# Completion semaphores for the Pool-queue moves of the last two FFN hidden pairs

A Trainium2 kernel in raw Bass, reviewed for correctness before it was run.

## The reference

~~~python
import jax, jax.numpy as jnp
from jax import lax
import numpy as np
D_MODEL = 1024
BATCH = 1
SEQ = 256
DEPTH = 2
CHUNK = 64
HEAD_DIM = 64
ROPE_THETA = 10000.0
NORM_EPS = 1e-6
A_GROUPS = 4
A_WIDTH = A_GROUPS * HEAD_DIM
A_BLOCK = 128
B_Q_HEADS = 8
B_KV_HEADS = 2
B_WINDOW = 128
B_WIN_CHUNKS = B_WINDOW // CHUNK
C_HEADS = 4
C_LATENT = 128
C_IDX_HEADS = 4
C_IDX_DIM = 64
C_TOPK_MAX = 256
C_Q_BLOCK = 128
D_GROUPS = 4
D_GROUP_DIM = 64
D_WIDTH = D_GROUPS * D_GROUP_DIM
D_POOL_SIZES = (2, 4, 8, 16)
N_BRANCH = 4
FFN_HIDDEN = ((-(-8 * D_MODEL // 3) + 255) // 256) * 256
IN_SIZES = (
    2 * A_WIDTH,
    B_Q_HEADS * HEAD_DIM,
    B_KV_HEADS * HEAD_DIM,
    B_KV_HEADS * HEAD_DIM,
    C_HEADS * HEAD_DIM,
    C_LATENT,
    C_IDX_HEADS * C_IDX_DIM,
    C_IDX_DIM,
    C_IDX_HEADS,
    D_WIDTH,
    N_BRANCH * D_MODEL,
)
IN_WIDTH = int(sum(IN_SIZES))
kernel_name = 'hybrid_gated_streaming_block'
def _split(t, sizes):
    idx = np.cumsum(sizes)[:-1].tolist()
    return jnp.split(t, idx, axis=-1)
def _rms_norm(x, g):
    xf = x.astype(jnp.float32)
    y = xf * lax.rsqrt(jnp.mean(xf * xf, axis=-1, keepdims=True) + NORM_EPS)
    return (y * g.astype(jnp.float32)).astype(x.dtype)
def _rope_tables(positions):
    inv_freq = ROPE_THETA ** (-jnp.arange(0, HEAD_DIM, 2, dtype=jnp.float32) / HEAD_DIM)
    ang = positions.astype(jnp.float32)[..., None] * inv_freq
    return jnp.cos(ang), jnp.sin(ang)
def _apply_rope(x, cos, sin):
    half = x.shape[-1] // 2
    xf = x.astype(jnp.float32)
    c = cos[:, :, None, :]
    s = sin[:, :, None, :]
    x1, x2 = xf[..., :half], xf[..., half:]
    return jnp.concatenate([x1 * c - x2 * s, x2 * c + x1 * s], axis=-1).astype(x.dtype)
def _gmlp_mixer(za, v_gain, w_spatial, b_spatial):
    Bsz, S, _ = za.shape
    u, v = jnp.split(za, 2, axis=-1)
    v = _rms_norm(v, v_gain)
    vb = v.reshape(Bsz, S // A_BLOCK, A_BLOCK, A_GROUPS, HEAD_DIM)
    i = np.arange(A_BLOCK)
    mask = (i[:, None] // CHUNK >= i[None, :] // CHUNK).astype(np.float32)
    w = w_spatial * jnp.asarray(mask, dtype=w_spatial.dtype)
    s = jnp.einsum('gij,bnjgc->bnigc', w, vb) + b_spatial.T[None, None, :, :, None]
    return u * s.reshape(Bsz, S, A_WIDTH)
def _swa_sink_mixer(q, k, v, q_gain, k_gain, sinks, cos, sin):
    Bsz, S = q.shape[:2]
    dt = q.dtype
    n_chunks = S // CHUNK
    groups = B_Q_HEADS // B_KV_HEADS
    q = _apply_rope(_rms_norm(q, q_gain), cos, sin)
    k = _apply_rope(_rms_norm(k, k_gain), cos, sin)
    qc = q.reshape(Bsz, n_chunks, CHUNK, B_KV_HEADS, groups, HEAD_DIM)
    kc = k.reshape(Bsz, n_chunks, CHUNK, B_KV_HEADS, HEAD_DIM)
    vc = v.reshape(Bsz, n_chunks, CHUNK, B_KV_HEADS, HEAD_DIM)
    offsets = list(range(B_WIN_CHUNKS - 1, -1, -1))
    def band(t):
        parts = [jnp.pad(t, ((0, 0), (o, 0), (0, 0), (0, 0), (0, 0)))[:, :n_chunks] for o in offsets]
        return jnp.concatenate(parts, axis=2)
    kb, vb = band(kc), band(vc)
    slot_off = np.repeat(np.array(offsets), CHUNK)
    valid = jnp.asarray(np.arange(n_chunks)[:, None] >= slot_off[None, :])
    scores = jnp.einsum('bcqhgd,bckhd->bchgqk', qc, kb).astype(jnp.float32) * (HEAD_DIM ** -0.5)
    scores = jnp.where(valid[None, :, None, None, None, :], scores, -jnp.inf)
    sink = sinks.astype(jnp.float32).reshape(B_KV_HEADS, groups)[None, None, :, :, None, None]
    m = jnp.maximum(jnp.max(scores, axis=-1, keepdims=True), sink)
    p = jnp.exp(scores - m)
    probs = (p / (jnp.sum(p, axis=-1, keepdims=True) + jnp.exp(sink - m))).astype(dt)
    out = jnp.einsum('bchgqk,bckhd->bcqhgd', probs, vb)
    return out.reshape(Bsz, S, B_Q_HEADS * HEAD_DIM)
def _dsa_mixer(q, latent, qi, ki, wi, q_gain, k_gain, latent_gain, w_uk, w_uv, cos, sin):
    Bsz, S = q.shape[:2]
    dt = q.dtype
    lat = _rms_norm(latent, latent_gain)
    k = jnp.einsum('bsl,ld->bsd', lat, w_uk)
    v = jnp.einsum('bsl,ld->bsd', lat, w_uv)
    q = _apply_rope(_rms_norm(q, q_gain), cos, sin)
    k = _apply_rope(_rms_norm(k, k_gain)[:, :, None, :], cos, sin)[:, :, 0, :]
    qi = _apply_rope(qi, cos, sin)
    ki = _apply_rope(ki[:, :, None, :], cos, sin)[:, :, 0, :]
    wi = wi * (C_IDX_HEADS ** -0.5)
    topk = min(C_TOPK_MAX, S // 4)
    n_blocks = S // C_Q_BLOCK
    key_chunk = jnp.arange(S) // CHUNK
    idx_scale = C_IDX_DIM ** -0.5
    attn_scale = HEAD_DIM ** -0.5
    def to_blocks(t):
        return jnp.swapaxes(t.reshape((Bsz, n_blocks, C_Q_BLOCK) + t.shape[2:]), 0, 1)
    def one_block(args):
        qb, qib, wib, blk = args
        t_chunk = (blk * C_Q_BLOCK + jnp.arange(C_Q_BLOCK)) // CHUNK
        adm = key_chunk[None, :] <= t_chunk[:, None]
        dots = jnp.einsum('bqhd,bsd->bhqs', qib, ki).astype(jnp.float32) * idx_scale
        score = jnp.einsum('bqh,bhqs->bqs', wib.astype(jnp.float32), jax.nn.relu(dots))
        score = jnp.where(adm[None], score, -jnp.inf)
        _, idx = lax.top_k(score, topk)
        valid = key_chunk[idx] <= t_chunk[None, :, None]
        kg = jax.vmap(lambda kk, ii: kk[ii])(k, idx)
        vg = jax.vmap(lambda vv, ii: vv[ii])(v, idx)
        logits = jnp.einsum('bqhd,bqkd->bhqk', qb, kg).astype(jnp.float32) * attn_scale
        logits = jnp.where(valid[:, None], logits, -jnp.inf)
        probs = jax.nn.softmax(logits, axis=-1).astype(dt)
        return jnp.einsum('bhqk,bqkd->bqhd', probs, vg)
    blk_ids = jnp.arange(n_blocks, dtype=jnp.int32)
    out = lax.map(one_block, (to_blocks(q), to_blocks(qi), to_blocks(wi), blk_ids))
    return jnp.swapaxes(out, 0, 1).reshape(Bsz, S, C_HEADS * HEAD_DIM)
def _pool_mixer(xd, w_group, scale):
    Bsz, S, _ = xd.shape
    xf = xd.astype(jnp.float32)
    cs = jnp.pad(jnp.cumsum(xf, axis=1), ((0, 0), (1, 0), (0, 0)))
    t = jnp.arange(S)
    pooled = []
    for g, w in enumerate(D_POOL_SIZES):
        csg = cs[..., g * D_GROUP_DIM:(g + 1) * D_GROUP_DIM]
        lo = jnp.maximum(t + 1 - w, 0)
        win_sum = csg[:, 1:] - jnp.take(csg, lo, axis=1)
        cnt = jnp.minimum(t + 1, w).astype(jnp.float32)[None, :, None]
        pooled.append(win_sum / cnt)
    pooled = jnp.stack(pooled, axis=2)
    mixed = (pooled - xf.reshape(Bsz, S, D_GROUPS, D_GROUP_DIM)).astype(xd.dtype)
    y = jnp.einsum('bsgc,gcd->bsgd', mixed, w_group).reshape(Bsz, S, D_WIDTH)
    return y * scale
def _hybrid_layer(x, cos, sin, norm_mix, w_in, a_v_gain, a_w_spatial, a_b_spatial, a_w_out,
                  b_q_gain, b_k_gain, b_sinks, b_w_out, c_q_gain, c_k_gain, c_latent_gain,
                  c_w_uk, c_w_uv, c_w_out, d_w_group, d_scale, d_w_out, w_o, norm_ffn,
                  w_gate_up, w_down):
    Bsz, S, _ = x.shape
    h = _rms_norm(x, norm_mix)
    z = jnp.einsum('bsd,de->bse', h, w_in)
    za, bq, bk, bv, cq, clat, ciq, cik, ciw, zd, zg = _split(z, IN_SIZES)
    ya = _gmlp_mixer(jax.nn.gelu(za), a_v_gain, a_w_spatial, a_b_spatial)
    yb = _swa_sink_mixer(bq.reshape(Bsz, S, B_Q_HEADS, HEAD_DIM),
                         bk.reshape(Bsz, S, B_KV_HEADS, HEAD_DIM),
                         bv.reshape(Bsz, S, B_KV_HEADS, HEAD_DIM),
                         b_q_gain, b_k_gain, b_sinks, cos, sin)
    yc = _dsa_mixer(cq.reshape(Bsz, S, C_HEADS, HEAD_DIM), clat,
                    ciq.reshape(Bsz, S, C_IDX_HEADS, C_IDX_DIM), cik, ciw,
                    c_q_gain, c_k_gain, c_latent_gain, c_w_uk, c_w_uv, cos, sin)
    yd = _pool_mixer(zd, d_w_group, d_scale)
    gates = jax.nn.sigmoid(zg).reshape(Bsz, S, N_BRANCH, D_MODEL)
    merged = (gates[:, :, 0] * (ya @ a_w_out) + gates[:, :, 1] * (yb @ b_w_out)
              + gates[:, :, 2] * (yc @ c_w_out) + gates[:, :, 3] * (yd @ d_w_out))
    x = x + merged @ w_o
    h2 = _rms_norm(x, norm_ffn)
    gate, up = jnp.split(h2 @ w_gate_up, 2, axis=-1)
    return x + (jax.nn.silu(gate) * up) @ w_down
def setup_inputs(seed: int = 0) -> dict:
    key = jax.random.key(seed)
    ks = jax.random.split(key, 32)
    f32 = jnp.float32
    def nrm(k, shape, scale):
        return jax.random.normal(k, shape, f32) * scale
    def gain(k, shape):
        return 1.0 + 0.02 * jax.random.normal(k, shape, f32)
    L = DEPTH
    x = jax.random.normal(ks[0], (BATCH, SEQ, D_MODEL), f32)
    offset = jax.random.randint(ks[1], (BATCH, 1), 0, 1024, dtype=jnp.int32)
    positions = (offset + jnp.arange(SEQ, dtype=jnp.int32)[None, :]).astype(jnp.int32)
    return {
        'x': x,
        'positions': positions,
        'norm_mix': gain(ks[2], (L, D_MODEL)),
        'w_in': nrm(ks[3], (L, D_MODEL, IN_WIDTH), D_MODEL ** -0.5),
        'a_v_gain': gain(ks[4], (L, A_WIDTH)),
        'a_w_spatial': nrm(ks[5], (L, A_GROUPS, A_BLOCK, A_BLOCK), A_BLOCK ** -0.5),
        'a_b_spatial': gain(ks[6], (L, A_GROUPS, A_BLOCK)),
        'a_w_out': nrm(ks[7], (L, A_WIDTH, D_MODEL), A_WIDTH ** -0.5),
        'b_q_gain': gain(ks[8], (L, HEAD_DIM)),
        'b_k_gain': gain(ks[9], (L, HEAD_DIM)),
        'b_sinks': nrm(ks[10], (L, B_Q_HEADS), 0.5),
        'b_w_out': nrm(ks[11], (L, B_Q_HEADS * HEAD_DIM, D_MODEL), (B_Q_HEADS * HEAD_DIM) ** -0.5),
        'c_q_gain': gain(ks[12], (L, HEAD_DIM)),
        'c_k_gain': gain(ks[13], (L, HEAD_DIM)),
        'c_latent_gain': gain(ks[14], (L, C_LATENT)),
        'c_w_uk': nrm(ks[15], (L, C_LATENT, HEAD_DIM), C_LATENT ** -0.5),
        'c_w_uv': nrm(ks[16], (L, C_LATENT, HEAD_DIM), C_LATENT ** -0.5),
        'c_w_out': nrm(ks[17], (L, C_HEADS * HEAD_DIM, D_MODEL), (C_HEADS * HEAD_DIM) ** -0.5),
        'd_w_group': nrm(ks[18], (L, D_GROUPS, D_GROUP_DIM, D_GROUP_DIM), D_GROUP_DIM ** -0.5),
        'd_scale': 1.0 + 0.1 * jax.random.normal(ks[19], (L, D_WIDTH), f32),
        'd_w_out': nrm(ks[20], (L, D_WIDTH, D_MODEL), D_WIDTH ** -0.5),
        'w_o': nrm(ks[21], (L, D_MODEL, D_MODEL), D_MODEL ** -0.5),
        'norm_ffn': gain(ks[22], (L, D_MODEL)),
        'w_gate_up': nrm(ks[23], (L, D_MODEL, 2 * FFN_HIDDEN), D_MODEL ** -0.5),
        'w_down': nrm(ks[24], (L, FFN_HIDDEN, D_MODEL), FFN_HIDDEN ** -0.5),
    }
def reference(x, positions, norm_mix, w_in, a_v_gain, a_w_spatial, a_b_spatial, a_w_out,
              b_q_gain, b_k_gain, b_sinks, b_w_out, c_q_gain, c_k_gain, c_latent_gain,
              c_w_uk, c_w_uv, c_w_out, d_w_group, d_scale, d_w_out, w_o, norm_ffn,
              w_gate_up, w_down):
    cos, sin = _rope_tables(positions)
    for l in range(DEPTH):
        x = _hybrid_layer(x, cos, sin, norm_mix[l], w_in[l], a_v_gain[l], a_w_spatial[l],
                          a_b_spatial[l], a_w_out[l], b_q_gain[l], b_k_gain[l], b_sinks[l],
                          b_w_out[l], c_q_gain[l], c_k_gain[l], c_latent_gain[l], c_w_uk[l],
                          c_w_uv[l], c_w_out[l], d_w_group[l], d_scale[l], d_w_out[l], w_o[l],
                          norm_ffn[l], w_gate_up[l], w_down[l])
    return x
_drawn_inputs = setup_inputs
def setup_inputs(seed=0):
    import zlib
    import numpy as np
    out = dict(_drawn_inputs(seed))
    spreads = {}
    factors = {'a_v_gain': 5.574,
     'a_b_spatial': 5.208,
     'b_q_gain': 8.0,
     'b_k_gain': 8.0,
     'b_sinks': 8.0,
     'c_q_gain': 8.0,
     'c_k_gain': 8.0,
     'c_latent_gain': 8.0,
     'norm_ffn': 2.856}
    for name, (base, spread) in spreads.items():
        noise = np.random.default_rng([zlib.crc32(name.encode()), seed]).standard_normal(out[name].shape)
        drawn = base * np.exp(spread * noise) if base else spread * noise
        out[name] = __import__('jax').numpy.asarray(drawn.astype(out[name].dtype))
    for name, factor in factors.items():
        out[name] = (out[name] * factor).astype(out[name].dtype)
    return out
~~~

## The kernel before

This version failed with a semaphore race:

~~~text
SemaphoreRace: DVE (I-2639) waits for semaphore $175 last_moved >= 256, which can be met by Pool (I-756) (incremented it to 16), Pool (I-757) (incremented it to 32), Pool (I-758) (incremented it to 48), Pool (I-759) (incremented it to 64), Pool (I-760) (incremented it to 80), Pool (I-761) (incremented it to 96), Pool (I-762) (incremented it to 112), Pool (I-763) (incremented it to 128), Pool (I-764) (incremented it to 144), Pool (I-765) (incremented it to 160), Pool (I-766) (incremented it to 176), Pool (I-767) (incremented it to 192), Pool (I-768) (incremented it to 208), Pool (I-769) (incremented it to 224), Pool (I-770) (incremented it to 240), Pool (I-771) (incremented it to 256) and also by Pool (I-759) (incremented it to 64), Pool (I-760) (incremented it to 80), Pool (I-761) (incremented it to 96), Pool (I-762) (incremented it to 112), Pool (I-763) (incremented it to 128), Pool (I-764) (incremented it to 144), Pool (I-765) (incremented it to 160), Pool (I-766) (incremented it to 176), Pool (I-767) (incremented it to 192), Pool (I-768) (incremented it to 208), Pool (I-769) (incremented it to 224), Pool (I-770) (incremented it to 240), Pool (I-771) (incremented it to 256), Pool (I-774) (incremented it to 272), Pool (I-775) (incremented it to 288), Pool (I-776) (incremented it [cut]
~~~

Parts that the change does not touch are left out, as marked.

~~~python
from contextlib import ExitStack
import numpy as np
import concourse.bass as bass
from concourse import mybir
F32 = mybir.dt.float32
F32R = mybir.dt.float32r
I32 = mybir.dt.int32
ALU = mybir.AluOpType
ACT = mybir.ActivationFunctionType
AX_X = mybir.AxisListType.X
P = 128
D_MODEL = 1024
SEQ = 256
DEPTH = 2
CHUNK = 64
HD = 64
ROPE_THETA = 10000.0
EPS = 1e-6
A_GROUPS = 4
A_WIDTH = A_GROUPS * HD
TOPK = SEQ // 4
D_POOLS = (2, 4, 8, 16)
FFN = 2816
TB = SEQ // P
KT = D_MODEL // P
C_ZA, C_BQ, C_BK, C_BV, C_CQ, C_LAT, C_IQ, C_IK, C_IW, C_ZD, C_ZG = (
    0, 512, 1024, 1152, 1280, 1536, 1664, 1920, 1984, 1988, 2244)
IN_WIDTH = C_ZG + 4 * D_MODEL
N = 512
PIECES = 4
FC = 256
NF = FFN // FC
SCALE = HD ** -0.5
NEG = -1e30
OUTSIDE = -2e38
TAKEN = -3e38
GELU_C = 0.7978845608028654
GELU_A = 0.044715
PROJ = [("idx", C_LAT, C_ZD - C_LAT), ("kv", C_BK, N), ("bq", C_BQ, N), ("za", C_ZA, N), ("zd", C_ZD, 256)]
BRANCHES = ["A", "D", "B", "C"]
BRANCH_ID = {"A": 0, "B": 1, "C": 2, "D": 3}
OUT_K = {"A": 2, "B": 4, "C": 2, "D": 2}
PAIRS = -(-NF // 2)
def pair_of(j):
    return range(2 * j, min(2 * j + 2, NF))
LAST = PAIRS - 1
assert len(pair_of(LAST)) == 1
DOWN_LAST = [NF - 3, NF - 2, NF - 1]
def plan_units():
# ... lines 50 to 74 left out
UNITS, FIRST = plan_units()
NU = len(UNITS)
RING = 5
assert NU % RING == 0
SLOT = []
for kind, _, _, k in UNITS:
    SLOT.append(SLOT[-1] if kind == "half" and k == 1 else len(set(SLOT)))
AT = {key: SLOT[u] for key, u in FIRST.items()}
SLOTS = SLOT[-1] + 1
def dmas_of(unit):
    return 2 if unit[0] == "gu" else 1
ATTN = [("B", 0), ("B", 1), ("C", 0), ("C", 1)]
# ... lines 87 to 107 left out
PE_AT = {"latT": 5, "TI": 5, "kv": 8, "wT": 8, "TK": 8, "idx0": 11, "TQ": 11, "idx1": 13, "TC": 17, "TJ": 17,
         "spatial": 12, "mixed": 12, "yaT": 13, "ydT": 14}
S_AT = [14, 19, 23, 25]
T_AT = [17, 22, 25, 27]
Y_AT = [19, 23, 27, 28]
INDEXED_AT = (12, 15)
# ... lines 114 to 139 left out
MAIN, MAIN_PER = numbered(main_uses())
MIX, MIX_PER = numbered(mixer_uses())
NORMS = ["mix", "lat", "K0", "K1", "Q0", "Q1", "ck", "v", "ffn"]
NORM_WIDTH = {n: {"K": 6, "Q": 8}.get(n[0], 2) for n in NORMS}
PLACE_OF_GAINS = {"K": 0, "Q": 1, "J": 1}
N_PARAMS = 7
N_LATE_PARAMS = 10
POOL_IDENT = 2
POOL_ANGLES = POOL_IDENT + 1 + HD // 2
POOL_CONSTS = POOL_ANGLES + 2 + 4 * len(D_POOLS)
N_AVERAGES = 2 * len(D_POOLS) + sum(w - 1 for w in D_POOLS)
TWO_PI = (6.28125, 0.0019350051879882812, 3.019916050561733e-07)
ROUNDER = 1.5 * 2 ** 23
TURNS = (0.0, 0.25)
ANGLE_STEPS = 2 + len(TURNS) + 2 + 2 * len(TWO_PI) + 2
HALVED = 2
TOPK_AT = {13: (0, 0, 3), 15: (0, 3, 4), 16: (0, 4, 6), 17: (0, 6, 8), 18: (1, 0, 2), 20: (1, 2, 4), 21: (1, 4, 5),
           22: (1, 5, 7), 23: (1, 7, 8)}
DVE_STEPS = 116
QUARTER = 32
QUARTERS = P // QUARTER
MOVES = QUARTERS * QUARTERS
# ... lines 162 to 166 left out
def trunk_kernel(nc, x, positions, norm_mix, w_in, a_v_gain, a_w_spatial, a_b_spatial, a_w_out,
# ... lines 168 to 171 left out
    with ExitStack() as ctx:
        def sb(name, shape, dt=F32):
            return ctx.enter_context(nc.sbuf_tensor(name, shape, dt))
        def sem(name):
            return ctx.enter_context(nc.semaphore(name))
# ... lines 177 to 225 left out
        ident = sb("ident", [P, P])
        inv_freq = sb("inv_freq", [P, HD // 2])
        pos_i = sb("pos_i", [P, TB], I32)
        pos_f = sb("pos_f", [P, TB])
        act_spare = sb("act_spare", [P, 1])
        cos_t = sb("cos_t", [P, TB, 2, HD // 2])
        sin_t = sb("sin_t", [P, TB, 2, HD // 2])
        cos_g = sb("cos_g", [P, 2, TB, HD])
        sin_g = sb("sin_g", [P, 2, TB, 2, HD // 2])
        g_mix = sb("g_mix", [P, KT])
        g_ffn = sb("g_ffn", [P, KT])
        g_v = sb("g_v", [P, A_WIDTH])
        g_head = sb("g_head", [P, 4, HD])
        g_lat = sb("g_lat", [P, P])
        sinks = sb("sinks", [P, 2, 2])
        b_sp = sb("b_sp", [P, A_GROUPS])
        w_sp = sb("w_sp", [P, A_GROUPS, P])
        w_grp = sb("w_grp", [P, 2, HD])
        s_grp = sb("s_grp", [P, 2])
        w_ukv = sb("w_ukv", [P, 2, HD])
        big = ctx.enter_context(nc.psum_tensor("big", [P, 4, N], F32))
        mix = ctx.enter_context(nc.psum_tensor("mix", [P, 4, N], F32))
        early = []
        def signal(name, per_layer):
            return Signal(sem(name), per_layer)
        def signal_from_1(name, per_layer):
            early.append(Signal(sem(name), per_layer, 1))
            return early[-1]
        landed = [signal(f"landed{s}", 16 * sum(dmas_of(u) for u in UNITS[s::RING])) for s in range(RING)]
        gain_in = signal("gain_in", 16)
        params_in = signal("params_in", 16 * N_PARAMS)
        late_params_in = signal("late_params_in", 16 * N_LATE_PARAMS)
        x_in = [[sem(f"x_in{tb}{h}") for h in range(2)] for tb in range(TB)]
        pos_in = sem("pos_in")
        mid_in = signal("mid_in", 32)
        hi_ready = sem("hi_ready")
        lo_ready = sem("lo_ready")
        first_in = [sem(f"first_in{u}") for u in range(HALVED)]
        first_high = sem("first_high")
        gain_turned = sem("gain_turned")
        gain_placed = sem("gain_placed")
        warm_in = sem("warm_in")
        place_free = signal("place_free", NU)
        main_full = [signal(f"main_full{b}", MAIN_PER[b]) for b in range(4)]
        main_drained = [signal_from_1(f"main_drained{b}", MAIN_PER[b]) for b in range(4)]
        mix_full = [signal(f"mix_full{b}", MIX_PER[b]) for b in range(4)]
        mix_drained = [signal_from_1(f"mix_drained{b}", MIX_PER[b]) for b in range(4)]
        squares = {n: signal(f"squares_{n}", 1 if n[0] in "KQ" else 2) for n in NORMS}
        ms_ready = signal("ms_ready", len(NORMS))
        rstd_ready = signal("rstd_ready", len(NORMS))
        scales_ready = signal("scales_ready", 2)
        act_hi_ready = signal("act_hi_ready", 12)
        act_lo_ready = signal_from_1("act_lo_ready", 8)
        lat_normed = signal("lat_normed", 1)
        wt_masked = signal("wt_masked", 1)
        roped = {n: signal(f"roped_{n}", 1) for n in "IKQCJ"}
        za_squared = signal("za_squared", 2)
        gelu_arg = signal("gelu_arg", 2)
        gelu_tanh = signal("gelu_tanh", 2)
        gelu_ready = signal("gelu_ready", 2)
        v_normed = signal("v_normed", 1)
        ya_ready = signal("ya_ready", 1)
        y_hi = signal("y_hi", 2 + len(ATTN))
        indexed = signal("indexed", 2)
        merge_product = signal("merge_product", 16)
        row_max = signal("row_max", len(ATTN))
        exp_ready = signal("exp_ready", TB)
        probs_ready = signal("probs_ready", len(ATTN))
        merged_ready = signal("merged_ready", 4)
        ffn_tanh = signal("ffn_tanh", 2 * NF)
        hid_moved = signal("hid_moved", 16 * MOVES * (LAST - 1))
        last_moved = signal("last_moved", 16 * MOVES * 2)
        hid_turned = signal("hid_turned", TB * PAIRS)
        hid_hi = signal("hid_hi", TB * PAIRS)
        hid_lo = signal("hid_lo", TB * PAIRS)
        dve_step = signal("dve_step", DVE_STEPS)
        const_pool = sem("const_pool")
        const_angles = sem("const_angles")
        centred = sem("centred")
        averages = sem("averages")
        const_sin = sem("const_sin")
        gained_tables = {n: signal(f"gained_tables_{n}", 3) for n in "QKJ"}
        stored = sem("stored")
        alone_dve, alone_pe, alone_sp, alone_act = (sem(f"alone_{e}") for e in ("dve", "pe", "sp", "act"))
        def main_bank(*use):
            return MAIN[use][0]
        def mix_bank(*use):
            return MIX[use][0]
        def main_is_full(l, *use):
            bank, n = MAIN[use]
            return main_full[bank].nth(l, n + 1)
        def main_is_drained(l, *use):
            bank, n = MAIN[use]
            return main_drained[bank].nth(l, n + 1)
        def main_is_free(l, *use):
            bank, n = MAIN[use]
            return main_drained[bank].nth(l, n)
        def mix_is_full(l, *use):
            bank, n = MIX[use]
            return mix_full[bank].nth(l, n + 1)
        def mix_is_drained(l, *use):
            bank, n = MIX[use]
            return mix_drained[bank].nth(l, n + 1)
        def mix_is_free(l, *use):
            bank, n = MIX[use]
            return mix_drained[bank].nth(l, n)
        def unit_landed(l, u):
            s = u % RING
            return landed[s].nth(l, 16 * sum(dmas_of(q) for q in UNITS[s:u + 1:RING]))
        def parts_split(l, u, half=1):
            n = l * NU + u + 1
            return n + min(n, HALVED) - (1 - half)
        def high_part(l, u, half=1):
            return (hi_ready if half else first_high), l * NU + u + 1
        def low_part(l, u, half=1):
            return lo_ready, parts_split(l, u, half)
        def gained_low(l, stage, tb, h):
            n = 2 * h + tb if (l, stage) == (0, "hT") else 2 * tb + h
            return act_lo_ready.nth(l, (0 if stage == "hT" else 4) + n + 1)
        def halves_of(l, u):
            return [(0, 0, 2), (1, 2, 4)] if l * NU + u < HALVED else [(1, 0, unit_pieces(u))]
        def unit_pieces(u):
            return PIECES // 2 if UNITS[u][0] == "half" else PIECES
        def unit_cols(u):
            return UNITS[u][2] if UNITS[u][0] == "in" else N
        def splits_in(l, slot):
            if slot >= SLOTS - 2:
                return [(l + 1, slot - SLOTS + 2)] if l + 1 < DEPTH else []
            if slot == AT["wo", 0] + 1:
                return []
            slots = (slot + 2, slot + 3) if slot == AT["wo", 0] else (slot + 2,)
            return [(l, u) for u in range(NU) if SLOT[u] in slots]
        def splits_at(l, slot):
            if (l, slot) == (0, 1):
                return splits_in(0, 1) + splits_in(0, 2)
            return [] if (l, slot) == (0, 2) else splits_in(l, slot)
        def arrived(u):
            return w_raw[:, u % RING, 0:unit_pieces(u), 0:unit_cols(u)]
        def high(u):
            return w_hi[:, u % RING, 0:unit_pieces(u), 0:unit_cols(u)]
        def low(u):
            return w_lo[:, u % RING, 0:unit_pieces(u), 0:unit_cols(u)]
        def tok(tb):
# ... lines 369 to 384 left out
        OUT_SLOT = {}
# ... lines 386 to 389 left out
        WO = AT["wo", 0]
        STEPS_FIRST = [AT["out", "A"], AT["out", "D"], WO, WO + 3]
        DN = {f: AT["dn", f] for f in range(NF)}
        HID_AT = {f: SLOT[FIRST["gu", f] + 2] for f in range(NF)}
        MOVE_AT = {j: HID_AT[pair_of(j)[-1]] for j in range(PAIRS)}
        TURN_AT = {j: MOVE_AT[j] + (3 if j < LAST - 1 else 2) for j in range(PAIRS)}
        EVICT_AT = {j: MOVE_AT[j] + (3 if j >= LAST - 1 else 5 if j else 4) for j in range(PAIRS)}
        STEPS_FIRST += [EVICT_AT[LAST - 1], EVICT_AT[LAST]]
        assert all(DN[2 * j] > EVICT_AT[j] > TURN_AT[j] for j in range(PAIRS))
        assert all(EVICT_AT[j] > DN[2 * j - 1] for j in range(1, LAST - 1)) and EVICT_AT[LAST] > DN[2 * LAST - 3]
        def pair_rows(j, tb):
            return merged[:, tb, N * (j % 2):N * (j % 2) + N]
# ... lines 402 to 407 left out
        def hid_by_value(j):
            return (logits if j == LAST else probs)[:].rearrange("p (t x) (y c) -> p t (x y) c", t=TB, y=2)
        def stationary(j):
            if j == LAST - 1:
                return [(0, 2, y_ac_hi, y_ac_lo), (2, 2, y_d_hi, y_d_lo)]
            return [(0, 2 * len(pair_of(j)), y_h_hi, y_h_lo)]
        def quarter(n):
            return slice(QUARTER * n, QUARTER * n + QUARTER)
        Y = {"A": (y_ac_hi, y_ac_lo), "C": (y_ac_hi, y_ac_lo), "D": (y_d_hi, y_d_lo), "B": (y_h_hi, y_h_lo)}
        HEADS = {"I": (heads_a, roped_a), "K": (heads_b, roped_b), "Q": (heads_a, roped_a),
# ... lines 418 to 423 left out
        def _(sp):
# ... lines 425 to 524 left out
            for l in range(DEPTH):
# ... lines 526 to 530 left out
                for u in range(2, NU):
# ... lines 532 to 538 left out
                    if u == FIRST["gate", "A", 0] + 2:
                        load_middle(l)
                    for j in range(LAST - 1):
                        for half in range(2):
                            if SLOT[u] == MOVE_AT[j] + RING - 1 + half:
# ... lines 544 to 551 left out
        def _(pool):
# ... lines 553 to 563 left out
            pool.wait_ge(const_pool, 1)
            nc.gpsimd.affine_select(out=ident[:], in_=ident[:], compare_op=ALU.not_equal, fill=1.0, base=0,
                                    pattern=[[-1, P]], channel_multiplier=1).then_inc(const_pool, 1)
            nc.gpsimd.memset(minus_half[:], -0.5).then_inc(const_pool, 1)
            for k in range(HD // 2):
                f = float(np.float32(ROPE_THETA ** (-2.0 * k / HD)))
                nc.gpsimd.memset(inv_freq[:, k:k + 1], f).then_inc(const_pool, 1)
            pool.wait_ge(const_pool, POOL_ANGLES)
            pool.wait_ge(pos_in, 16)
            nc.gpsimd.tensor_copy(pos_f[:], pos_i[:]).then_inc(const_angles, 1)
            pool.wait_ge(const_angles, 1)
            nc.gpsimd.tensor_tensor(angle, inv_freq[:].unsqueeze(1).to_broadcast([P, TB, HD // 2]),
                                    pos_f[:].unsqueeze(2).to_broadcast([P, TB, HD // 2]), ALU.mult
                                    ).then_inc(const_angles, 1)
            pool.wait_ge(const_angles, 2)
            for k, turn in enumerate(TURNS):
                nc.gpsimd.tensor_scalar(turns[:, k], angle, 1.0 / (2 * np.pi), turn, ALU.mult, ALU.add
                                        ).then_inc(const_angles, 1)
            done = 2 + len(TURNS)
            pool.wait_ge(const_angles, done)
            nc.gpsimd.tensor_scalar(turns, turns, ROUNDER, None, ALU.add).then_inc(const_angles, 1)
            pool.wait_ge(const_angles, done + 1)
            nc.gpsimd.tensor_scalar(turns, turns, ROUNDER, None, ALU.subtract).then_inc(const_angles, 1)
            pool.wait_ge(const_angles, done + 2)
            done += 2
            at = angle.rearrange("p t k -> p (t k)").unsqueeze(1).to_broadcast([P, len(TURNS), TB * HD // 2])
            flat = [b.rearrange("p a t k -> p a (t k)") for b in (turns, reduced, whole)]
            for part in TWO_PI:
                nc.gpsimd.tensor_scalar(flat[2], flat[0], -part, None, ALU.mult).then_inc(const_angles, 1)
                pool.wait_ge(const_angles, done + 1)
                nc.gpsimd.tensor_tensor(flat[1], flat[2], at, ALU.add).then_inc(const_angles, 1)
                done += 2
                pool.wait_ge(const_angles, done)
                at = flat[1]
            power(0, "mix")
            for k, turn in enumerate(TURNS):
                if turn:
                    nc.gpsimd.tensor_scalar(reduced[:, k], reduced[:, k], float(np.float32(turn * 2 * np.pi)), None,
                                            ALU.add).then_inc(const_angles, 1)
                    done += 1
                    pool.wait_ge(const_angles, done)
            nc.gpsimd.tensor_scalar(reduced, reduced, 3.1415925, -3.1415925, ALU.min, ALU.max
                                    ).then_inc(const_angles, 1)
            done += 1
            assert done == ANGLE_STEPS
            def gain_tables(l, kind):
                place, g, half = PLACE_OF_GAINS[kind], "QKJ".index(kind), HD // 2
                if kind == "J":
                    pool.wait_ge(*roped["Q"].nth(l, 1))
                if kind == "K":
                    if l == 0:
                        pool.wait_ge(const_sin, 4)
                    pool.wait_ge(*params_in.nth(l, params_in.per_layer))
                nc.gpsimd.tensor_tensor(cos_g[:, place], cos_t[:].rearrange("p t a k -> p t (a k)"),
                                        g_head[:, g:g + 1, :].to_broadcast([P, TB, HD]), ALU.mult
                                        ).then_inc(gained_tables[kind].sem, 1)
                for a in range(2):
                    nc.gpsimd.tensor_tensor(sin_g[:, place, :, a, :], sin_t[:, :, a, :],
                                            g_head[:, g:g + 1, half * (1 - a):half * (2 - a)].to_broadcast([P, TB, half]),
                                            ALU.mult).then_inc(gained_tables[kind].sem, 1)
            def move_pair(l, j, quarters):
                if quarters[0] == 0:
                    for f in pair_of(j):
                        for tb in range(TB):
                            pool.wait_ge(*mix_is_drained(l, "gu", f, tb))
                    if j == LAST - 1:
                        pool.wait_ge(*hid_turned.nth(l, TB * j))
                for a in quarters:
                    for b in range(QUARTERS):
                        c0, n = N * (j % 2) + P * b, len(pair_of(j)) * 2 * QUARTER
                        nc.gpsimd.dma_start(hid_by_value(j)[quarter(b), :, a, 0:n], merged[quarter(a), :, c0:c0 + n]
                                             ).then_inc(last_moved.sem, 16)
            def bounded_averages():
                done = POOL_ANGLES
                pool.wait_ge(averages, N_AVERAGES)
                for tile, width in ((pool_a, SEQ), (pool_b, P)):
                    nc.gpsimd.affine_select(out=tile[:], in_=tile[:], compare_op=ALU.is_ge, fill=0.0, base=0,
                                            pattern=[[0, len(D_POOLS)], [1, width]], channel_multiplier=-1
                                            ).then_inc(const_pool, 1)
                done += 2
                pool.wait_ge(const_pool, done)
                for g, w in enumerate(D_POOLS):
                    for tile, width in ((pool_a, SEQ), (pool_b, P)):
                        nc.gpsimd.affine_select(out=tile[:, g, :], in_=tile[:, g, :], compare_op=ALU.is_ge,
                                                fill=0.0, base=w - 1, pattern=[[-1, width]], channel_multiplier=1
                                                ).then_inc(const_pool, 1)
            def centred_averages():
                done = POOL_ANGLES + 2 + 2 * len(D_POOLS)
                pool.wait_ge(const_pool, done)
                for g, w in enumerate(D_POOLS):
                    for tile, first in ((pool_a, w - 1), (pool_b, 0)):
                        at = tile[:, g, first:P]
                        nc.gpsimd.affine_select(out=at, in_=at, compare_op=ALU.not_equal,
                                                fill=float(np.float32(1.0 / w) - np.float32(1.0)), base=-first,
                                                pattern=[[-1, P - first]], channel_multiplier=1
                                                ).then_inc(const_pool, 1)
                done += 2 * len(D_POOLS)
                assert done == POOL_CONSTS
            for l in range(DEPTH):
                for name in NORMS:
                    if (l, name) == (0, "mix"):
                        bounded_averages()
                    else:
                        power(l, name)
                    for kind in {"lat": "KQ", "v": "J"}.get(name, ""):
                        gain_tables(l, kind)
                    if (l, name) == (0, "ck"):
                        centred_averages()
                for j in (LAST - 1, LAST):
                    move_pair(l, j, range(QUARTERS))
        @block.scalar
        def _(act):
            def tables():
                act.wait_ge(const_angles, ANGLE_STEPS)
                nc.scalar.activation(sin_t[:, :, 1, :], reduced[:, 0], ACT.Sin).then_inc(const_sin, 1)
                nc.scalar.activation(cos_t[:, :, 0, :], reduced[:, 1], ACT.Sin).then_inc(const_sin, 1)
                act.wait_ge(const_sin, 2)
                nc.scalar.activation(sin_t[:, :, 0, :], sin_t[:, :, 1, :], ACT.Copy, scale=-1.0).then_inc(const_sin, 1)
                nc.scalar.activation(cos_t[:, :, 1, :], cos_t[:, :, 0, :], ACT.Copy).then_inc(const_sin, 1)
            def split(l, u, only=None):
                for half, a, b in halves_of(l, u):
                    if only in (None, half):
                        act.wait_ge(*unit_landed(l, u))
                        nc.scalar.activation(high(u)[:, a:b], arrived(u)[:, a:b], ACT.Copy).then_inc(hi_ready, 1)
            def sum_squares(name, col, src, dst):
                nc.scalar.activation(dst, src, ACT.Square, accum_out=ss[:, NORMS.index(name), col:col + 1]
                                     ).then_inc(squares[name].sem, 1)
            def x_squares(l, name, tb):
                if name == "ffn":
                    for c in range(2):
                        act.wait_ge(*main_is_drained(l, "wo", c, tb))
                else:
                    for h in range(2):
                        act.wait_ge(x_in[tb][h], 16)
                    for c in range(2):
                        act.wait_ge(*main_drained[main_bank("dn", c, tb)].nth(l, 0))
                spare = gates[:, tb] if (l, name) == (0, "mix") else (logits, probs)[tb][:]
                sum_squares(name, tb, xs[:, tb, :], spare.rearrange("p h k -> p (h k)"))
            def first_gained(tb, h):
                bank = mix_bank("hT", tb, h)
                act.wait_ge(*mix_is_full(0, "hT", tb, h))
                for j in range(4):
                    k = 4 * h + j
# ... lines 707 to 805 left out
            def steps(l, s):
# ... lines 807 to 884 left out
                for j in range(PAIRS):
                    if s == EVICT_AT[j]:
                        if j == LAST:
                            act.wait_ge(*place_free.nth(l, RING + FIRST["dn", 2 * j - 3] + 1))
                        elif 0 < j < LAST - 1:
                            act.wait_ge(*place_free.nth(l, RING + FIRST["dn", 2 * j - 1] + 1))
                        for tb in range(TB):
# ... lines 892 to 948 left out
        def _(dve):
# ... lines 950 to 1135 left out
                                            mask_c[:, mask_cols(tb)].unsqueeze(1).to_broadcast([P, 2, keys(tb)]),
                                            ALU.add).then_inc(mix_drained[bank].sem, 1)
                for odd in range(2):
                    dve.wait_ge(*mix_is_drained(l, "S", i, odd))
                step(l, nc.vector.tensor_reduce(row[:, 0, 0:heads], logits[:, :, 0:keys(tb)], AX_X, ALU.max))
                nc.vector.tensor_scalar(row[:, 1, 0:heads], row[:, 0, 0:heads], -SCALE, None, ALU.mult
                                        ).then_inc(row_max.sem, 1)
            def softmax_out(l, i):
                m, tb = ATTN[i]
                heads = 8 if m == "B" else 4
                total, factor = row[:, 4, 0:heads], row[:, 6, 0:heads]
                if m == "B":
                    for odd in range(2):
                        dve.wait_ge(*mix_is_drained(l, "S", i, odd))
                    step(l, nc.vector.tensor_tensor(row[:, 5, :], total, row[:, 3, :], ALU.add))
                    total = row[:, 5, :]
                else:
                    dve.wait_ge(*exp_ready.nth(l, tb + 1))
                step(l, nc.vector.reciprocal(factor, total))
                if m == "C":
                    parts = [(probs[:, :, 0:keys(tb)], factor)]
                elif tb == 0:
                    parts = [(weights_b[:, cc::2, 0:chunk_keys(tb, cc)], factor[:, cc::2]) for cc in range(2)]
                else:
                    parts = [(weights_b, factor)]
                for p, r in parts:
                    ins = nc.vector.tensor_tensor(p, p, r.unsqueeze(2).to_broadcast(list(p.shape)), ALU.mult)
                ins.then_inc(probs_ready.sem, 1)
            def y_low(l, n, hi, lo, scale, *use, k=2, cols=N):
                bank = mix_bank(*use)
                dve.wait_ge(*y_hi.nth(l, n))
                nc.vector.scalar_tensor_tensor(out=lo, in0=mix[:, bank, 0:cols].rearrange("p (k t) -> p k t", k=k),
                                               scalar=scale, in1=hi.bitcast(F32), op0=ALU.mult, op1=ALU.subtract
                                               ).then_inc(mix_drained[bank].sem, 1)
            def merge(l, b, c, tb):
                bank = main_bank("out", b, c, tb)
                dst = merged[:, tb, c * N:(c + 1) * N]
                dve.wait_ge(*main_is_full(l, "out", b, c, tb))
                dve.wait_ge(*main_is_drained(l, "gate", b, c, tb))
                t = dst if b == BRANCHES[0] else gates[:, tb, c, :]
                nc.vector.scalar_tensor_tensor(out=t, in0=gates[:, tb, c, :], scalar=1.0, in1=big[:, bank, :],
                                               op0=ALU.add, op1=ALU.mult).then_inc(merge_product.sem, 1)
                merges[0] += 1
                dve.wait_ge(*merge_product.nth(l, merges[0]))
                if b == BRANCHES[0]:
                    nc.vector.memset(row[:, 7, 0:1], 0.0).then_inc(main_drained[bank].sem, 1)
                    return
                nc.vector.tensor_tensor(dst, dst, t, ALU.add).then_inc(main_drained[bank].sem, 1)
            merges = [0]
            def add_residual(l, *use):
                _, c, tb = use
                bank = main_bank(*use)
                dst = xs[:, tb, c * N:(c + 1) * N]
                dve.wait_ge(*main_is_full(l, *use))
                nc.vector.tensor_tensor(dst, big[:, bank, :], dst, ALU.add).then_inc(main_drained[bank].sem, 1)
            def hidden(l, f, tb):
                bank = mix_bank("gu", f, tb)
                cols = slice(FC * (f % 2), FC * (f % 2) + FC)
                h = gates[:, tb, 1, cols]
                dve.wait_ge(*ffn_tanh.nth(l, 2 * f + tb + 1))
                step(l, nc.vector.scalar_tensor_tensor(out=h, in0=gates[:, tb, 0, cols], scalar=1.0,
                                                       in1=mix[:, bank, 0:FC], op0=ALU.add, op1=ALU.mult))
                for k in range(2):
                    part = slice(k * P, (k + 1) * P)
                    ins = nc.vector.scalar_tensor_tensor(out=hidden_at(f, k, tb), in0=by_quarters(h[:, part]),
                                                         scalar=ffn_scale[:, tb:tb + 1],
                                                         in1=by_quarters(mix[:, bank, FC + k * P:FC + (k + 1) * P]),
                                                         op0=ALU.mult, op1=ALU.mult)
                ins.then_inc(mix_drained[bank].sem, 1)
            def turn_pair(l, j):
                dve.wait_ge(*(hid_moved.nth(l, 16 * MOVES * (j + 1)) if j < LAST - 1 else
                              last_moved.nth(l, 16 * MOVES * (j - LAST + 2))))
                n = 2 * len(pair_of(j))
                for tb in range(TB):
                    nc.vector.transpose(hid_t[:, tb, 0:n].rearrange("p k (a q) -> p k a q", a=QUARTERS),
                                        hid_by_value(j)[:, tb, :, 0:n * QUARTER].rearrange("p a (k c) -> p k a c", k=n)
                                        ).then_inc(hid_turned.sem, 1)
            def hidden_low(l, j, tb):
                dve.wait_ge(*hid_hi.nth(l, TB * j + tb + 1))
                for k, n, hi, lo in stationary(j):
                    ins = nc.vector.tensor_tensor(lo[:, 0:n, tok(tb)], hid_t[:, tb, k:k + n],
                                                  hi[:, 0:n, tok(tb)].bitcast(F32), ALU.subtract)
                ins.then_inc(hid_lo.sem, 1)
            def steps(l, s):
                for b in BRANCHES:
                    order = [(c, tb) for tb in range(TB) for c in range(2)] if OUT_K[b] == 2 else \
                            [(c, tb) for c in range(2) for tb in range(TB)]
                    for c, tb in order:
                        if s == OUT_SLOT[b, c, tb] + 1 and b == "B":
                            merge(l, b, c, tb)
                if s == 3:
                    scales(l, "mix", 0)
                if s == 3:
                    mean_of_sums(l, "lat", P)
                if s == 4:
                    dve.wait_ge(*params_in.nth(l, params_in.per_layer))
                    r = norm_factor(l, "lat")
                    for tb in range(TB):
                        ins = nc.vector.scalar_tensor_tensor(out=lat[:, tb, :], in0=lat[:, tb, :], scalar=r[:, tb:tb + 1],
                                                             in1=g_lat[:], op0=ALU.mult, op1=ALU.mult)
                    ins.then_inc(lat_normed.sem, 1)
                for tb in range(TB):
                    if s == 2 + tb + (1 if l == 0 else 0):
                        if l == 0:
                            dve.wait_ge(const_sin, 4)
                        dve.wait_ge(*main_is_drained(l, "proj", "idx", tb))
                        rope(l, "I", heads_a, roped_a, tb, 5, [(0, 4, 1, 0), (4, 5, 2, 4)], tb == 1)
                if s == PE_AT["wT"] + 1:
                    dve.wait_ge(*mix_is_drained(l, "wT"))
                    nc.vector.memset(spatial_t[CHUNK:P, :, 0:CHUNK], 0.0).then_inc(wt_masked.sem, 1)
                for tb in range(TB):
                    if s == 4 + tb:
                        head_squares(l, f"K{tb}", 6)
                    if s == 5 + tb:
                        norm_heads(l, f"K{tb}", heads_b, tb, 0, 2)
                        rope(l, "K", heads_b, roped_b, tb, 2, [(0, 2, 2, 0)], tb == 1)
                    if s == 6 + tb:
                        head_squares(l, f"Q{tb}", 8)
                    if s == (7, 9)[tb]:
                        norm_heads(l, f"Q{tb}", heads_a, tb, 0, 8)
                        rope(l, "Q", heads_a, roped_a, tb, 8, [(0, 8, 1, 0)], tb == 1)
                if s == 9:
                    mean_of_sums(l, "ck", HD)
                if s == 12:
                    r = norm_factor(l, "ck")
                    for tb in range(TB):
                        ins = nc.vector.scalar_tensor_tensor(out=heads_c[:, tb, 0, :], in0=heads_c[:, tb, 0, :],
                                                             scalar=r[:, tb:tb + 1], in1=g_head[:, 3, :],
                                                             op0=ALU.mult, op1=ALU.mult)
                    step(l, ins)
                    for tb in range(TB):
                        rope(l, "C", heads_c, roped_c, tb, 1, [(0, 1, 2, 0)], tb == 1)
                    gated(l)
                    dve.wait_ge(*mix_is_full(l, "TQ", 1))
                    for tb in range(TB):
                        norm_heads(l, f"K{tb}", heads_b, tb, 2, 4)
                        rope(l, "J", heads_b[:, :, 2:6], roped_a, tb, 4, [(0, 4, 1, 0)], tb == 1)
                for tb in range(TB):
                    if s == 8 + tb:
                        gelu_args(l, tb)
                    if s == 10 + tb - (1 if tb else 0):
                        gelu_end(l, tb)
                if s == 11:
# ... lines 1279 to 1784 left out
_INS = ['x', 'positions', 'norm_mix', 'w_in', 'a_v_gain', 'a_w_spatial', 'a_b_spatial', 'a_w_out',
# ... lines 1786 to 1788 left out
def kernel(**inputs):
# ... lines 1790 to 1793 left out
    for name in _INS:
        a = np.ascontiguousarray(inputs[name])
        arrays[f"in_{name}"] = a
        args.append(nc.dram_tensor(f"in_{name}", a.shape, mybir.dt.from_np(a.dtype), kind="ExternalInput").ap())
    args.append(nc.dram_tensor("out_y", (1, SEQ, D_MODEL), F32, kind="ExternalOutput").ap())
# ... lines 1799 to 1802 left out
~~~

## The change

The last two pairs of FFN hidden activations are moved between partition quarters by DMAs issued from the Pool queue, after which DVE transposes them block by block. The earlier version counted both pairs on one semaphore, and the wait for the first pair could be met by increments of the second. The change gives each of the two pairs its own semaphore, which counts 16 DMAs of 16 in each layer. The producer and the waiter both index that semaphore by pair.

~~~diff
--- before.py
+++ after.py
@@ -293,9 +293,9 @@
         probs_ready = signal("probs_ready", len(ATTN))
         merged_ready = signal("merged_ready", 4)
         ffn_tanh = signal("ffn_tanh", 2 * NF)
         hid_moved = signal("hid_moved", 16 * MOVES * (LAST - 1))
-        last_moved = signal("last_moved", 16 * MOVES * 2)
+        last_moved = {j: signal(f"last_moved_{j}", 16 * MOVES) for j in (LAST - 1, LAST)}
         hid_turned = signal("hid_turned", TB * PAIRS)
         hid_hi = signal("hid_hi", TB * PAIRS)
         hid_lo = signal("hid_lo", TB * PAIRS)
         dve_step = signal("dve_step", DVE_STEPS)
@@ -631,9 +631,9 @@
                 for a in quarters:
                     for b in range(QUARTERS):
                         c0, n = N * (j % 2) + P * b, len(pair_of(j)) * 2 * QUARTER
                         nc.gpsimd.dma_start(hid_by_value(j)[quarter(b), :, a, 0:n], merged[quarter(a), :, c0:c0 + n]
-                                             ).then_inc(last_moved.sem, 16)
+                                             ).then_inc(last_moved[j].sem, 16)
             def bounded_averages():
                 done = POOL_ANGLES
                 pool.wait_ge(averages, N_AVERAGES)
                 for tile, width in ((pool_a, SEQ), (pool_b, P)):
@@ -1203,9 +1203,9 @@
                                                          op0=ALU.mult, op1=ALU.mult)
                 ins.then_inc(mix_drained[bank].sem, 1)
             def turn_pair(l, j):
                 dve.wait_ge(*(hid_moved.nth(l, 16 * MOVES * (j + 1)) if j < LAST - 1 else
-                              last_moved.nth(l, 16 * MOVES * (j - LAST + 2))))
+                              last_moved[j].nth(l, 16 * MOVES)))
                 n = 2 * len(pair_of(j))
                 for tb in range(TB):
                     nc.vector.transpose(hid_t[:, tb, 0:n].rearrange("p k (a q) -> p k a q", a=QUARTERS),
                                         hid_by_value(j)[:, tb, :, 0:n * QUARTER].rearrange("p a (k c) -> p k a c", k=n)
~~~

## The check

The check is the build for the chip, then a run in the instruction-level simulator with its race detector on. The run must end, and the outputs must be finite and agree with the reference within bounds. The ways it can end:

A. it passes
B. a data race: two accesses to the same memory (SBUF, PSUM or DRAM) that nothing orders, a PSUM bank conflict among them
C. a semaphore race: a wait that different increments can meet, or an increment or clear that is not ordered with a wait and can change what the wait sees
D. deadlock or hang: instructions wait on each other for ever, whether the build finds the cycle, the simulator stops, or the run times out
E. NaN or inf turns up in an output or on the way
F. wrong values: finite, but they differ from the reference by more than the check allows
G. a read of memory that was never written or still holds another tile's data, or an access out of bounds
H. the build refuses the kernel: no space, an operand or instruction that the hardware rules do not allow, or a check of the builder such as low-precision accumulation
I. the chip stops the program with an error

## The review, before the run

**Counts.** `FFN = 2816` and `FC = 256` give `NF = 11`, `PAIRS = 6` and `LAST = 5`. Pool therefore moves pairs 4 and 5. `move_pair` is called with `range(QUARTERS)`, so each pair issues 4 × 4 = 16 DMAs of 16, which is 256 per layer. The new `last_moved[j]` has 256 per layer, and the wait is `last_moved[j].nth(l, 16 * MOVES)`: 256 in layer 0 and 512 in layer 1. Each wait needs every increment issued on its semaphore so far, so the unordered completion of the 16 DMAs cannot matter.

**Cross-pair ambiguity.** The old log shows pair 4 as I-756 to I-771 and pair 5 from I-774, with only two waits between them. Pair 5 could therefore stand in for unfinished DMAs of pair 4. With two semaphores no pair 5 DMA touches the count for pair 4.

**Cross-layer ambiguity.** Layer 1 uses the same two semaphores. Its DMAs come after `pool.wait_ge(*mix_is_drained(l, "gu", f, tb))`. DVE makes those increments in `hidden`, later in its program than the layer 0 waits in `turn_pair`. A layer 1 increment cannot reach a layer 0 wait.

**`hid_moved`.** It still serves pairs 0 to 3 on one semaphore. These pairs share `probs`, so each move has to follow the previous pair's `hid_turned`, which follows the wait. The SP lines that would show this are left out. The reported wait, `turn_pair(4)`, comes after those four in DVE order, and none of them was reported.

**`probs` and `logits` as landing buffers.**
- Pair 4 overwrites `probs` only after `hid_turned.nth(l, TB * j)`, that is 8 transposes, which covers pairs 0 to 3.
- Pair 5 uses `logits`, so it needs no such wait.
- ACT uses `logits` as a dump in `x_squares(l, "ffn", 0)`. Pool's power step for `ffn` sits before the moves in Pool's order and depends on those squares.
- In layer 1 the dump for `mix` waits on the `dn` drains, which DVE signals after both turns.

**`merged` as source.** Pair 5 reuses columns 512 and up from pair 3; pair 4 reuses the columns of pair 2. DVE writes the new rows after `turn_pair` of the old pair (`TURN_AT[j] = MOVE_AT[j] + 3`), and that turn waited for the old DMAs. The new DMAs wait for the drains attached to the last write of each `hidden`.

**`hid_t` reuse.** `TURN_AT[5]` is `MOVE_AT[5] + 2`, and pair 4 is evicted at `MOVE_AT[4] + 3`. With about two slots per FFN chunk, turn 5 comes after it. `hidden_low` waits for ACT's `hid_hi`, so both readers should finish before the overwrite. The step that calls `hidden_low` is not shown.

**Deadlock.** No new condition is awaited. Pool needs the drains of chunks 8, 9 and 10 and the turns of pairs 0 to 3. DVE produces all of these before it waits for the matching move. Pool's layer 1 work follows both moves and is not needed by them.

**Shapes.** For pair 5, `n = 64`: two 32-column groups in each 128-column block. `turn_pair` splits them with `k = 2` and `c = 32`, which matches. The 32 × 32 transposes put the channel on the partition and the token on the free axis.

**Build.** The dictionary keys are 4 and 5. The conditional expression looks up `last_moved[j]` only for `j >= LAST - 1`. The declarations shown come to fewer than 100 semaphores, so one more fits under the 256 on the core, of which some are reserved. A use of `last_moved` in the omitted text would break as a dictionary access, but the diff converts all three visible ones.

**Numerics.** Nothing is computed differently.

The place that deserves the least trust is the tail after the old stopping point: evictions of pairs 4 and 5, the last down products and all of layer 1. The previous run may not have reached it, and much of it is not shown.

Chances: A 76%, B 7%, C 7%, D 2%, E 1%, F 4%, G 1%, H 2%, I 0%.

Forecast: A

## The result

The version failed with a data race.

~~~text
RaceCondition: Single-core race (core 0)
WRITE(probs_t) without proper synchronization with prior op READ(probs_t) which is DVE instruction #427, but this WRITE is only synchronized with DVE instructions through #425.
Prior Instruction I-2644 : DVE TensorTensor wait:S[hid_hi]>=9 out=[dt.float32r@y_ac_lo_set:[[512, 128], [256, 2], [1, 128]]] in=[dt.float32@probs_t_set:[[1024, 128], [1, 256]], dt.float32@y_ac_hi_set:[[512, 128], [256, 2], [1, 128]]] op=AluOpType.subtract 
Current Instruction I-2652 : DVE StreamTranspose wait:S[last_moved_5]>=256 out=[dt.float32@probs_t_set:[[1024, 128], [1, 256]]] in=[dt.float32@logits_set:[[1024, 128], [32, 2], [128, 4], [1, 32]]]  update:S[hid_turned]++1
~~~

## The repair

A later version passed the same check. Against the failing version:

~~~diff
--- before.py
+++ after.py
@@ -1200,18 +1200,20 @@
                     ins = nc.vector.scalar_tensor_tensor(out=hidden_at(f, k, tb), in0=by_quarters(h[:, part]),
                                                          scalar=ffn_scale[:, tb:tb + 1],
                                                          in1=by_quarters(mix[:, bank, FC + k * P:FC + (k + 1) * P]),
                                                          op0=ALU.mult, op1=ALU.mult)
                 ins.then_inc(mix_drained[bank].sem, 1)
             def turn_pair(l, j):
                 dve.wait_ge(*(hid_moved.nth(l, 16 * MOVES * (j + 1)) if j < LAST - 1 else
                               last_moved[j].nth(l, 16 * MOVES)))
                 n = 2 * len(pair_of(j))
+                if j > 0:
+                    dve.wait_ge(*hid_lo.nth(l, TB * j))
                 for tb in range(TB):
                     nc.vector.transpose(hid_t[:, tb, 0:n].rearrange("p k (a q) -> p k a q", a=QUARTERS),
                                         hid_by_value(j)[:, tb, :, 0:n * QUARTER].rearrange("p a (k c) -> p k a c", k=n)
                                         ).then_inc(hid_turned.sem, 1)
             def hidden_low(l, j, tb):
                 dve.wait_ge(*hid_hi.nth(l, TB * j + tb + 1))
                 for k, n, hi, lo in stationary(j):
                     ins = nc.vector.tensor_tensor(lo[:, 0:n, tok(tb)], hid_t[:, tb, k:k + n],
                                                   hi[:, 0:n, tok(tb)].bitcast(F32), ALU.subtract)
~~~

## Why

**The fault.** It is a write-after-read hazard on `hid_t`, with both accesses on DVE. The tool names the storage `probs_t`, and its row of 1024 elements fits `TB` × 4 × 128.

`hidden_low` reads `hid_t[:, tb, k:k + n]`. The next pair's `turn_pair` writes `hid_t[:, tb, 0:n]`. The one wait in `turn_pair` does not ask for those reads to be finished.

**The two instructions.** I-2644 waits for `hid_hi` ≥ 9. In layer 0, `hid_hi.nth(l, TB * j + tb + 1)` gives 9 for `j = 4`, `tb = 0`. Pair 4 takes two entries from `stationary`, and the output `y_ac_lo` identifies the first, with `k = 0`, `n = 2`. It reads two blocks of 128, which are the printed 256 elements.

I-2652 carries the wait `last_moved_5` ≥ 256, so it is the first transpose of pair 5 in layer 0. Pair 5 has `n = 2`, so it writes `hid_t[:, 0, 0:2]`, the same 256 elements.

**What the waits prove.**
- `last_moved[5]` rises after Pool's `mix_is_drained` waits for chunk 10, which lead back to DVE's `hidden`. `move_pair` waits on `hid_turned` only for `j == LAST - 1`, and it has no wait on `hid_lo`.
- `hid_hi` tells DVE that ACT has produced the high parts. It is waited for before DVE's own read, so it cannot prove that read complete.

The tool puts everything these chains cover at DVE instruction #425. The read is #427.

The signal that would close the gap exists already: `ins.then_inc(hid_lo.sem, 1)` at the end of `hidden_low`. `turn_pair` did not wait for it.

**Relation to the change.** Splitting `last_moved` did not create this. The old wait for pair 5 would have been 512 on the shared semaphore and would have led back through the same Pool waits (not run in that form past the semaphore race). The old run reported I-2639, earlier in DVE order than I-2644. The new run gets past it, so the split removed the reported semaphore race and let the check reach the next fault.

**The repair.** The two added lines are `if j > 0:` and `dve.wait_ge(*hid_lo.nth(l, TB * j))`. For `j = 5` in layer 0 the wait is for 10. Pairs 0 to 4 each give `TB = 2` increments, so 10 means that all their `hidden_low` calls are finished.

For pair 4 the increment sits on the second subtraction of each `tb`. The first one, I-2644, is covered because it precedes that instruction in DVE's queue, and the tool also counts completion as "through" an instruction number.

This orders the overwrite after the read, so it is a real ordering and does not merely silence the report. The later version passes the check. The producers of the awaited count precede the wait on the same engine, so the wait adds no cycle.

**Not settled.**
- The tool does not say which instruction #425 is.
- Whether the wait is needed for `j` from 1 to 4 is not shown. The failing run reported none of those turns, and the unit schedule that fixes their distances is left out.
- The guard `j > 0` leaves layer 1's pair 0 without the new wait. The passing run shows that something else orders it, but not what.

## On a chip

Harm on a chip looks unlikely but is not ruled out (not run). The Trainium skill's PSUM page calls VectorE's queue strict FIFO, and if pair 4's `tb` are taken in order (the calling step is not shown), three more subtractions of that pair stand between this read and the transpose. The skill's VectorE page warns against relying on same-engine order, but what it measured is read-after-write, not this write-after-read case.

## The review in hindsight

The review looked at the right buffer and closed it with the wrong signal: "`hidden_low` waits for ACT's `hid_hi`, so both readers should finish before the overwrite." `hid_hi` is waited for before DVE's read begins, so it speaks for ACT and not for DVE. For the second reader the review gave only DVE program order, and it named no wait that follows that read.

The printed code was sufficient to doubt this. For the last two pairs `turn_pair` has one wait, on `last_moved[j]`. Following it back through `move_pair` gives `mix_is_drained` and, for pair 4 only, `hid_turned`. `hid_lo` appears in neither. `merge` shows that this kernel does not trust DVE order by itself, there for a read after a write: it does `dve.wait_ge(*merge_product.nth(l, merges[0]))` on DVE's own increment.

The slot arithmetic, turn 5 after eviction 4, established program order only. The same arithmetic put `hidden_low` of pair 4 close before the overwrite, possibly after chunk 10's drains, where the Pool wait proves nothing about it.

The review rightly named the evictions of pairs 4 and 5 as part of the least trusted place, and its semaphore counts for the change hold. It gave B 7%.

## What to carry to other kernels

When a buffer is reused, list every reader and find for each a wait, ahead of the overwrite, on a signal that is raised once the read has completed, or, for a reader on the overwriting engine, an explicit drain between the two; a wait that the reader performs before reading does not prove that read complete. Readers on the overwriting engine belong on that list, because the race detector did not accept program order on DVE as synchronisation here. After a repair that only splits a semaphore, trace again the code beyond the old stopping point, since faults there may never have been reported.
